# A change to a kernel

A Trainium2 kernel in raw Bass. Each change is traced through the code before it is run; then its result is given, and at the end why.

## The inputs

From the reference program:

~~~python
D_MODEL = 1024
BATCH = 1
SEQ = 256
DEPTH = 2
D_MIX = D_MODEL
RET_HEADS = 4
RET_HEAD_DIM = 128
RET_WIDTH = RET_HEADS * RET_HEAD_DIM
RET_CHUNK = 128
GDN_HEADS = 4
GDN_HEAD_DIM = 128
GDN_WIDTH = GDN_HEADS * GDN_HEAD_DIM
GDN_CHUNK = 64
CONV_K = 5
D_FF = 2816
MEM_LEN = 256
XATTN_HEADS = 4
XATTN_HEAD_DIM = D_MODEL // XATTN_HEADS
ROPE_BASE = 10000.0
NORM_EPS = 1e-6
N_SUBLAYERS = 4
IN_COLS = 4 * RET_WIDTH + 4 * GDN_WIDTH + 4 * GDN_HEADS
IN_SPLITS = (RET_WIDTH, 2 * RET_WIDTH, 3 * RET_WIDTH, 4 * RET_WIDTH,
             4 * RET_WIDTH + 3 * GDN_WIDTH, 4 * RET_WIDTH + 4 * GDN_WIDTH,
             4 * RET_WIDTH + 4 * GDN_WIDTH + 2 * GDN_HEADS)
DEPTH_2 = 1
CHUNK = 64
D_MIX_2 = D_MODEL
N_GROUPS = 4
GW = D_MIX_2 // N_GROUPS
HEAD_DIM = 64
N_HEADS_GROUP = GW // HEAD_DIM
ATTN_LEFT_CHUNKS = 8
N_BAND = ATTN_LEFT_CHUNKS + 1
REL_CLIP = 256
ATTN_SCALE = HEAD_DIM ** -0.5
NEG_INF = -1e30
RWKV_W_RANK = 32
RWKV_A_RANK = 32
RWKV_G_RANK = 64
LRU_CONV = 4
def setup_inputs(seed=0):
    out = dict(first_inputs(seed))
    for name, value in second_inputs(seed + 1).items():
        if name != "x":
            out[name + "_2"] = value
    return out
def setup_inputs(seed=0):
    import zlib
    import numpy as np
    out = dict(_drawn_inputs(seed))
    spreads = {}
    factors = {'gdn_norm': 3.545,
     'norm_mix_post_2': 2.952,
     'norm_mlp_pre_2': 2.791,
     'norm_mlp_post_2': 3.252,
     'attn_rel_bias_2': 5.705,
     'hgrn_norm_2': 5.191,
     'rwkv_w2_2': 4.658,
     'rwkv_a0_2': 5.795,
     'rwkv_ln_w_2': 5.56,
     'rwkv_ln_b_2': 25.096,
     'lru_conv_b_2': 28.24,
     'lru_wa_2': 139.944,
     'lru_ba_2': 200.0,
     'lru_bx_2': 200.0,
     'lru_wx_2': 34.208,
     'lru_lambda_2': 25.224,
     'lru_conv_w_2': 8.0}
    for name, (base, spread) in spreads.items():
        noise = np.random.default_rng([zlib.crc32(name.encode()), seed]).standard_normal(out[name].shape)
        drawn = base * np.exp(spread * noise) if base else spread * noise
        out[name] = __import__('jax').numpy.asarray(drawn.astype(out[name].dtype))
    for name, factor in factors.items():
        out[name] = (out[name] * factor).astype(out[name].dtype)
    return out
~~~

## The kernel

This version passes the check below. Parts that the changes do not touch are left out, as marked.

~~~python
from contextlib import ExitStack
import numpy as np
import concourse.bass as bass
from concourse import mybir
F32 = mybir.dt.float32
F32R = mybir.dt.float32r
I32 = mybir.dt.int32
ALU = mybir.AluOpType
ACT = mybir.ActivationFunctionType
AXX = mybir.AxisListType.X
MUL, ADD, SUB, MAX, MIN = ALU.mult, ALU.add, ALU.subtract, ALU.max, ALU.min
P = 128
TOK = 256
NT = TOK // P
D = 1024
KD = D // P
# ... lines 17 to 21 left out
EPS = 1e-6
# ... lines 23 to 25 left out
class Queue:
    def __init__(self, sem):
        self.sem, self.count, self.steps, self.seen = sem, 0, [], {}
    def wait(self, marks):
        for sem, value in marks:
# ... lines 31 to 33 left out
    def do(self, after, *instructions):
        self.wait(after)
        self.steps += [lambda e, f=f: f() for f in instructions[:-1]]
        self.steps.append(lambda e, f=instructions[-1]: f().then_inc(self.sem, 1))
        self.count += 1
        return (self.sem, self.count)
    def last(self):
        return [(self.sem, self.count)] if self.count else []
    def dma(self, after, sem, total, dst, src):
        self.wait(after)
        self.steps.append(lambda e: e.dma_start(dst, src).then_inc(sem, 16))
# ... lines 45 to 48 left out
def shape_constants():
# ... lines 50 to 54 left out
    for name in ("fwd", "bwd"):
        masks = []
        for b in LEVELS:
            m = (i // (2 * b) == j // (2 * b)) & (i % (2 * b) >= b) & (j % (2 * b) < b)
            masks.append(f(m if name == "fwd" else m.T))
# ... lines 60 to 68 left out
    parts["headcol"] = f(i // 64 == np.arange(2)[None, :])
# ... lines 70 to 74 left out
    at, where = 0, {}
# ... lines 76 to 79 left out
def build(nc, a, out, dbg=None):
    _, const_at = shape_constants()
    with ExitStack() as ctx:
        def sb(name, shape, dt=F32):
            return ctx.enter_context(nc.sbuf_tensor(name, shape, dt))
# ... lines 85 to 87 left out
        V, S, G, T = nc.vector, nc.scalar, nc.gpsimd, nc.tensor
        psum = ctx.enter_context(nc.psum_tensor("psum", [P, 8, 512], F32))
        ring = sb("weight_ring", [P, NSLOT, SLAB])
# ... lines 91 to 93 left out
        x = sb("x", [P, NT, D])
        xnT = sb("xnT", [P, KD, TOK])
        memkT = sb("memkT", [P, KD, TOK])
        memv = sb("memv", [P, NT, D])
        mixT = xnT
        consts = sb("consts", [P, max(e for _, e in const_at.values())])
        gains = sb("gains", [P, 96])
        taps = sb("taps", [P, 120])
        vecs = sb("vecs", [P, 48])
        post_w = sb("post_w", [P, 1, D])
        cosT = sb("cosT", [P, TOK])
        sinT = sb("sinT", [P, TOK])
        ssq = sb("ssq", [P, 4])
        sp_l = sb("softplus_lambda", [P, 2])[:, :]
        lt, lb = sb("lambda_steps", [P, 6]), sb("forget_floor", [P, 8])
        lt, lb = (v[:, :].rearrange("p (a b) -> p a b", b=2) for v in (lt, lb))
        inv_rms = sb("inv_rms", [P, 4])
        softmax_s = sb("softmax_s", [P, 16])
        minus_half = sb("minus_half", [P, 16])
# ... lines 113 to 125 left out
        def carve(*shape):
            n = int(np.prod(shape))
            assert arena_at[0] + n <= ARENA, (arena_at, n)
            v = arena[:, arena_at[0]:arena_at[0] + n]
            arena_at[0] += n
            assert arena_at[0] <= ARENA - keep_tail[0], arena_at
            names = "abcd"[:len(shape)]
            if len(shape) == 1:
                return v
            return v.rearrange(f"p ({' '.join(names)}) -> p {' '.join(names)}",
                               **{names[k]: shape[k] for k in range(1, len(shape))})
        def C(name):
            lo, hi = const_at[name]
            return consts[:, lo:hi]
        ident = C("ident")
# ... lines 141 to 147 left out
        def V_(after, *f):
            return dve.do(after, *f)
        load_sems = {}
        def load(dst, src, after=(), group="setup"):
            if group not in load_sems:
                load_sems[group] = [sem(f"{group}_landed"), 0]
            g = load_sems[group]
            g[1] += 16
            return sp.dma(after, g[0], g[1], dst, src)
        bank_free = [[] for _ in range(8)]
# ... lines 158 to 163 left out
        def slab(src, rows, cols):
# ... lines 165 to 168 left out
            mark = sp.dma(slot_free[s], slot_landed[s], slot_loads[s], view, src)
# ... lines 170 to 174 left out
        def mm(o, l, r, start=True, stop=True):
            return lambda: T.matmul(o, l, r, start=start, stop=stop)
# ... lines 177 to 180 left out
        def project_T(w, c0, srcT, after, banks=(4, 5, 6, 7)):
# ... lines 182 to 188 left out
        def project_N(w, c0, srcT, after, n=256, banks=(4, 5, 6, 7)):
# ... lines 190 to 214 left out
        def split(src, hi, lo, after):
            mh = act.do(after, lambda: S.copy(hi, src))
            return V_([mh], lambda: V.tensor_tensor(lo, src, hi.bitcast(F32), SUB))
        cuts = [0]
        class SplitStream:
# ... lines 220 to 222 left out
            def load(self, n):
                self.loaded = [slab(*source) for source in self.sources[:n]]
# ... lines 225 to 272 left out
        load(x[:, :, :], a["x"][0].rearrange("(t p) d -> p t d", p=P), group="first")
        load(consts[:, 0:P], a["consts"][:, 0:P], group="first")
        flat_rows = lambda v: v.rearrange("a b c -> (a b c)" if len(v.shape) == 3 else "a b -> (a b)").rearrange("(r c) -> r c", c=P)
        r = 0
        for name in ("norm_pre", "mem_norm", "norm_mix_pre_2", "norm_mlp_pre_2"):
            v = flat_rows(a[name])
            first = load(staging[r:r + v.shape[0], :], v, group="first")
            r += v.shape[0]
        half_set = pool.do([], lambda: G.memset(minus_half[:, :], -0.5))
        t0 = pe.do([first], tr(psum[:, 4, 0:96], staging[0:96, :]))
        gains_set = V_([t0], lambda: V.tensor_copy(gains[:, :], psum[:, 4, 0:96]))
        bank_free[4] = [gains_set]
        for q in (pe, act, pool, dve):
            q.wait([first, gains_set, half_set])
# ... lines 287 to 293 stand in the diff
            load(late_staging[0:120, 0, :], a["gdn_conv"].rearrange("l j (r c) -> (l j r) c", c=P))
# ... lines 295 to 301 stand in the diff
                r += v.shape[0]
            vec_at["end"] = r
# ... lines 304 to 311 stand in the diff
            n = vec_at["end"]
            b, free = take()
            t0 = pe.do(free, tr(psum[:, b, 0:120], late_staging[0:120, 0, :]), tr(psum[:, b, 256:256 + n], late_staging[0:n, 1, :]))
            m = V_([t0], lambda: V.tensor_copy(taps[:, :], psum[:, b, 0:120]),
                   lambda: V.tensor_copy(vecs[:, 0:n], psum[:, b, 256:256 + n]))
            bank_free[b] = [m]
            for q in (dve, act):
                q.wait([m])
            yield
            yield from rotary_tables()
            yield from recurrent_constants()
        def vec(name, k=0):
            c = vec_at[name] + k
            return vecs[:, c:c + 1]
        def inverse_root(dst, src, after, scale, eps=EPS, gain=1.0):
# ... lines 327 to 332 stand in the diff
            return root
        def normed_columns(src, scaled, dstT, gain_at, t, root, split_too, banks, held):
            marks = []
            for g in range(2):
                half = slice(512 * g, 512 * g + 512)
                m = act.do([root], lambda half=half: S.mul(scaled[:, t, half], src[:, t, half], inv_rms[:, t:t + 1]))
                b, free = take(banks)
                mt = pe.do([m] + free, *[tr(psum[:, b, P * j:P * j + P],
                                            scaled[:, t, P * (4 * g + j):P * (4 * g + j + 1)]) for j in range(4)])
                c = gain_at + 4 * g
                piece = dstT[:, 4 * g:4 * g + 4, P * t:P * t + P]
                mv = V_([mt] + held, lambda b=b, piece=piece, c=c: V.tensor_tensor(
                    piece, psum[:, b, :].rearrange("p (j n) -> p j n", j=4),
                    gains[:, c:c + 4].unsqueeze(2).to_broadcast([P, 4, P]), MUL))
                bank_free[b] = [mv]
                marks.append((g, piece, mv))
            ready = []
            for g, piece, mv in marks:
                if split_too:
                    hi, lo = (x_hl[:, i, 4 * g:4 * g + 4, P * t:P * t + P] for i in range(2))
                    mh = act.do([mv] + held, lambda hi=hi, piece=piece: S.copy(hi, piece))
# ... lines 354 to 356 left out
        def norm_T(src, dstT, gain_at, scaled, after, split_too=False, banks=(4, 5, 6, 7)):
            roots = [normed_rows(src, scaled, t, after[t]) for t in range(NT)]
            ready = [normed_columns(src, scaled, dstT, gain_at, t, roots[t], split_too, banks, []) for t in range(NT)]
            return [ready[0][0], ready[1][0]], [ready[0][1], ready[1][1]]
        def recurrent_constants():
            lam = vecs[:, vec_at["lru_lambda_2"]:vec_at["lru_lambda_2"] + 2]
            e_, z_, q_ = lt[:, 0], lt[:, 1], lt[:, 2]
            ml = act.do([], lambda: S.activation(e_, lam, ACT.Abs))
            ml = act.do([ml], lambda: S.activation(e_, e_, ACT.Exp, scale=-1.0))
            ml = V_([ml], lambda: V.tensor_scalar(z_, e_, 2.0, None, ADD))
            ml = V_([ml], lambda: V.reciprocal(z_, z_))
# ... lines 368 to 380 left out
            lgt = vecs[:, vec_at["hgrn_lb_logits_2"]:vec_at["hgrn_lb_logits_2"] + 2]
            m = V_([], lambda: V.tensor_tensor(lb[:, 0], lgt, lgt, SUB))
            m = act.do([m], lambda: S.activation(lb[:, 0], lb[:, 0], ACT.Exp))
            m = V_([m], lambda: V.reciprocal(lb[:, 1], lb[:, 0]))
# ... lines 385 to 388 left out
        def rotary_tables():
# ... lines 390 to 393 left out
            m = V_([m], lambda: V.tensor_scalar(ang, ang, C("freq"), None, MUL))
# ... lines 395 to 406 left out
        def load_post(src, k):
            return load(post_w[:, k, :], src.partition_broadcast(P), x_marks[0] + x_marks[1], group="post_gain")
        normed = [None]
        def residual(done, wmark, half, following_norm, held=()):
# ... lines 411 to 415 left out
            def length(t):
                m = act.do([done[t]] + held, lambda: S.activation(sc[t], h[t], ACT.Square, accum_out=ssq[:, t:t + 1]))
                return inverse_root(inv_rms[:, t:t + 1], ssq[:, t:t + 1], [m], 1.0 / D, gain=half)
            def add(t, root):
                ma = V_([root, wmark], lambda: V.scalar_tensor_tensor(sc[t][:, 0], h[t][:, 0], inv_rms[:, t:t + 1], w[:, 0], MUL, MUL))
                mp = pool.do([ma], lambda: G.tensor_tensor(x[:, t, 0:512], x[:, t, 0:512], stage_scratch[:, t, 0:512], ADD))
# ... lines 422 to 437 left out
        def dump(name, tile, marks):
            if dbg and name in dbg:
                load(dbg[name], tile, marks + dve.last() + act.last() + pool.last() + pe.last(), group="dump")
# ... lines 441 to 449 left out
        def ffn(stream, post_src, following_norm, aside=iter(())):
# ... lines 451 to 458 left out
            for i in range(n_groups):
# ... lines 460 to 474 left out
                for j, (b, m) in enumerate(evac):
                    ma = act.do([m] + h32_read[j], lambda b=b, j=j: S.activation(silu[:, j, :], psum[:, b, 0:256], ACT.Silu))
# ... lines 477 to 498 left out
        def inverses(systems, size, per, masks, levels, fill, LM, W, taken, banks):
# ... lines 500 to 504 left out
            eye = ident[0:p, 0:p].unsqueeze(1).to_broadcast([p, per, size])
# ... lines 506 to 508 left out
            for n in range(len(levels)):
                last = n == len(levels) - 1
                for s, st in enumerate(state):
                    mk = C(masks[s])[0:p, P * n:P * n + size].unsqueeze(1).to_broadcast([p, per, size])
                    lmm = pool.do(st["lm"] + lm_read[s], lambda s=s, st=st, mk=mk: G.tensor_tensor(
# ... lines 514 to 525 left out
                    st["w"] = act.do([m] + st["w_read"], lambda s=s, bv=bv: S.copy(W[0:p, s], bv))
# ... lines 527 to 530 left out
                for s, st in enumerate(state):
                    b2, b2v, free2 = bank()
                    m2 = pe.do([st["w"]] + free2 + st["x"], *[mm(b2v[:, h, :], st["X"][:, h, :], W[0:p, s, h, :]) for h in range(per)])
                    st["w_read"] = [m2]
# ... lines 535 to 538 left out
                    st["xt"] = [V_([m2], lambda st=st, b2v=b2v: V.tensor_tensor(st["XT"], st["XT"], b2v, SUB))]
# ... lines 540 to 545 left out
        def softplus(dst, src, scratch, after):
            m = act.do(after, lambda: S.activation(scratch, src, ACT.Abs))
            m = act.do([m], lambda: S.activation(scratch, scratch, ACT.Exp, scale=-1.0))
            m = act.do([m], lambda: S.activation(scratch, scratch, ACT.Ln, bias=1.0))
            return V_([m], lambda: V.scalar_tensor_tensor(dst, src, 0.0, scratch, MAX, ADD))
        WORK8 = tuple(range(8))
        def mixer(l, following):
            stage_start(held)
            w = a["w_in"][l]
            W = 512
            BANKS = (2, 3, 4, 5, 6, 7)
            mix = carve(NT, D)
            ready = normed[0][0] + normed[0][1]
            colN = lambda c0, n=256: project_N(w, c0, xnT, ready, n, banks=BANKS)
            colT = lambda c0: project_T(w, c0, xnT, ready, banks=BANKS)
# ... lines 561 to 567 left out
            m = act.do([m], lambda b=b: S.copy(abT, psum[0:16, b, 0:256]))
# ... lines 569 to 573 left out
            m = V_([m], lambda: V.tensor_tensor(g_a, ab[:, :, 0:8], dtb[:, 8 * l:8 * l + 8].unsqueeze(1).to_broadcast([P, NT, 8]), ADD))
            m = softplus(g, g_a, sp_s, [m])
            gm = V_([m, mea], lambda: V.scalar_tensor_tensor(g, g, -1.0, ea.unsqueeze(1).to_broadcast([P, NT, 8]), MUL, MUL))
            raw = carve(12, TOK + 4)
            qkv = carve(12, TOK)
            zero = pool.do([], lambda: G.memset(raw[:, :, 0:2], 0.0), lambda: G.memset(raw[:, :, TOK + 2:TOK + 4], 0.0))
            silu_done = []
            for i in range(6):
                b, pv, m = colT(4 * W + 256 * i)
                if i == 0:
                    mload = load(memv[:, :, :], a["mem"][0].rearrange("(t p) d -> p t d", p=P), held, group="memory")
                if i == 2:
                    wmark = load_post(a["norm_post"][l, 1], 0)
                m = act.do([m, zero], lambda i=i, pv=pv: S.copy(raw[:, 2 * i:2 * i + 2, 2:TOK + 2], pv))
# ... lines 588 to 591 left out
                for j in range(1, 5):
                    mc = [V_([mc[c - 2 * i]], lambda c=c, j=j, tap=tap: V.scalar_tensor_tensor(
# ... lines 594 to 599 left out
                silu_done.append(act.do([mc], lambda i=i: S.activation(qkv[:, 2 * i:2 * i + 2, :], qkv[:, 2 * i:2 * i + 2, :], ACT.Silu)))
# ... lines 601 to 617 left out
            for i in range(4):
# ... lines 619 to 623 left out
                pv = psum[:, b, :].rearrange("p (a b) -> p a b", a=2)
# ... lines 625 to 660 left out
            L, X, XT = carve(4, 4, P), carve(4, 4, P), carve(4, 4, P)
# ... lines 662 to 667 left out
            for c, (d, t) in enumerate(combos):
# ... lines 669 to 673 left out
                m2 = V_([m1], *[lambda h=h, c=c, bv=bv: V.tensor_scalar(dec[:, 1, h, :], bv[:, h, :], Gn[:, c, h:h + 1], 0.0, SUB, MIN) for h in range(4)])
# ... lines 675 to 712 left out
            def rotary(i):
                src, rot_s = qr[:, 2 * i:2 * i + 2, :], pt_ring[i % 2]
                b, free = take(BANKS)
                pv = psum[:, b, :].rearrange("p (a b) -> p a b", a=2)
                m = pe.do([r_marks[("r", i)]] + free, mm(psum[:, b, :], C("rotate"), src.rearrange("p a b -> p (a b)")))
                ms = V_([m] + ret["pt"][i % 2], lambda: V.tensor_tensor(rot_s, pv, sinT[:, :].unsqueeze(1).to_broadcast([P, 2, TOK]), MUL))
# ... lines 719 to 741 left out
            def retained(t):
# ... lines 743 to 746 left out
                m = V_(ret["o"] + before, lambda: V.tensor_reduce(mu, bv, AXX, ADD))
                m = V_([m], lambda: V.tensor_scalar(mu, mu, 1.0 / HD, None, MUL))
                mc = V_([m] + ret["decay"][0] + ret["decay"][1], lambda: V.tensor_tensor(o, bv, bc(mu), SUB))
                bank_free[t] = [mc]
                ms = act.do([mc] + ret["pt"][0] + before, lambda: S.activation(sq_r, o, ACT.Square))
                mr = V_([ms], lambda: V.tensor_reduce(var, sq_r, AXX, ADD))
                mr = inverse_root(var, var, [mr], 1.0 / HD)
                m = V_([mr], lambda: V.tensor_tensor(o, o, bc(var), MUL))
                m = pool.do([m, r_marks[("g", 0)], r_marks[("g", 1)]], lambda: G.tensor_tensor(ret_o[:, t], ret_o[:, t], rg[:, t, :], MUL))
                ret["ln"] = [m]
            fills = [] + mem_jobs
            for i in range(4):
                fills.append(lambda i=i: keep(*colT(256 * i), qr[:, 2 * i:2 * i + 2, :], ("r", i)))
            for i in range(2):
                fills.append(lambda i=i: keep(*colN(2 * W + 256 * i), rv[:, :, 256 * i:256 * i + 256], ("v", i)))
                fills += [lambda i=i: rotary(2 * i), lambda i=i: rotary(2 * i + 1)]
            for i in range(2):
                fills.append(lambda i=i: keep(*colN(3 * W + 256 * i), rg[:, :, 256 * i:256 * i + 256], ("g", i), ACT.Silu))
                fills += [lambda i=i: retain(2 * i), lambda i=i: retain(2 * i + 1)]
            for i in range(2):
                fills.append(lambda i=i: keep(*colN(7 * W + 256 * i), z[:, :, 256 * i:256 * i + 256], ("z", i), ACT.Silu))
                fills.append(lambda i=i: retained(i))
            z_ready = []
            def gain_z():
                for t in range(NT):
                    zt = z[:, t, :].rearrange("p (h n) -> p h n", h=4)
                    z_ready.append(pool.do([r_marks[("z", 0)], r_marks[("z", 1)]], lambda zt=zt: G.tensor_tensor(
                        zt, zt, gnw[:, P * l:P * l + P].unsqueeze(1).to_broadcast([P, 4, P]), MUL)))
# ... lines 775 to 781 left out
            xts = inverses([(L[:, c], X[:, c], XT[:, c], [lmarks[c]]) for c in range(4)], P, 4,
                           ["fwd", "fwd", "bwd", "bwd"], LEVELS, fill,
# ... lines 784 to 789 left out
            out_step, out_finish = project_out(a["w_out"][l], mixT)
            retained_T = to_T(ret_o, mixT, ret["ln"], range(4))
# ... lines 792 to 794 left out
            for c, (d, t) in enumerate(combos):
# ... lines 796 to 801 left out
                if t != first[d]:
# ... lines 803 to 805 left out
                    m = act.do([m], lambda c=c, bv2=bv2: S.copy(wT[:, c], bv2))
# ... lines 807 to 811 left out
            for d in range(2):
# ... lines 813 to 817 left out
                m = act.do([m] + list(kbm.values()) + list(ktm.values()), lambda d=d, bv=bv: S.copy(state[:, d], bv))
# ... lines 819 to 828 left out
            for t in range(NT):
# ... lines 830 to 840 left out
                ms = act.do([m] + list(wm.values()), lambda sq=sq, bv=bv: S.activation(sq, bv, ACT.Square))
                mr = V_([ms], lambda sq=sq, t=t: V.tensor_reduce(r4[:, t], sq, AXX, ADD))
                mr = inverse_root(r4[:, t], r4[:, t], [mr], 1.0 / HD)
# ... lines 844 to 849 left out
            mixed = to_T(mix[:, :, W:2 * W], mixT, mix_marks, range(4, 8))
            arena_free = everything()
            done = out_finish(mixed)
# ... lines 853 to 857 left out
        def to_T(src, dstT, after, tiles=range(KD), banks=(4, 5, 6, 7)):
            marks = []
            tiles = list(tiles)
            for t in range(NT):
                for g in range(0, len(tiles), 4):
                    n = min(4, len(tiles) - g)
                    b, free = take(banks)
                    m = pe.do((after[t] if isinstance(after[0], list) else after) + free, *[tr(psum[:, b, P * j:P * j + P], src[:, t, P * (g + j):P * (g + j + 1)]) for j in range(n)])
                    m = V_([m], lambda b=b, g=g, t=t, n=n: V.tensor_copy(
                        dstT[:, tiles[g]:tiles[g] + n, P * t:P * t + P], psum[:, b, 0:P * n].rearrange("p (j n) -> p j n", j=n)))
                    bank_free[b] = [m]
                    marks.append(m)
            return marks
        def cross_sources(l):
            return [columns(a["xattn_q"][l], 256 * i) for i in range(4)] + [rows(a["xattn_o"][l], 2 * i) for i in range(4)]
        def cross(l, stream):
# ... lines 874 to 879 left out
            def query(i):
                b, pv, m = split_project_T(stream, ready)
                m = act.do([m] + ready[0] + ready[1], lambda: S.copy(qT[:, 2 * i:2 * i + 2, :], pv))
# ... lines 883 to 886 left out
            scale = 256 ** -0.5
            def weigh(h):
# ... lines 889 to 891 left out
                pv = psum[:, b, :].rearrange("p (t m) -> p t m", t=2)
                m = V_([m], lambda: V.tensor_reduce(top[:, h], pv, AXX, MAX))
                m = V_([m], lambda: V.tensor_scalar(top[:, h], top[:, h], -scale, None, MUL))
                for t in range(NT):
                    m = act.do([m], lambda t=t: S.activation(prob[:, h, t, :], pv[:, t, :], ACT.Exp, bias=top[:, h, t:t + 1],
                                                             scale=scale, accum_out=total[:, h, t:t + 1]))
                bank_free[b] = [m]
                m = V_([m], lambda: V.reciprocal(total[:, h], total[:, h]))
# ... lines 900 to 907 left out
            def attend(h):
# ... lines 909 to 911 left out
                m = act.do([m], lambda: S.copy(oT[:, 2 * h:2 * h + 2, :], psum[:, b, :].rearrange("p (j t) -> p j t", j=2)))
# ... lines 913 to 957 left out
        plan["ffn1", 0].load(3)
# ... lines 959 to 971 left out
        def mixer2(following):
# ... lines 973 to 978 left out
            A0, H0, R0, U0 = 0, 768, 1792, 2688
            ready = normed[0][0] + normed[0][1]
            colT = lambda c0: project_T(w, c0, xnT, ready, banks=WORK8)
            colN = lambda c0: project_N(w, c0, xnT, ready, banks=WORK8)
            def kept(job, dst, fn=None, after=(), **kw):
                b, pv, m = job
                if fn is None:
                    m = act.do([m] + list(after), lambda: S.copy(dst, pv))
                else:
                    m = act.do([m] + list(after), lambda: S.activation(dst, pv, fn, **kw))
                bank_free[b] = [m]
                return m
            def half_sums(src, after, banks=WORK8):
                b, free = take(banks)
                m = pe.do(list(after) + free, mm(psum[:, b, :], C("half"), src))
                return b, psum[:, b, :].rearrange("p (j t) -> p j t", j=2), m
            qa, ka, va = carve(2, TOK), carve(2, TOK), carve(NT, 256)
            marks = {}
            def attention_in():
                b, pv, m = colT(A0)
                marks["q"] = act.do([m], lambda pv=pv: S.mul(qa, pv, 64 ** -0.5))
                bank_free[b] = [marks["q"]]
# ... lines 1001 to 1007 stand in the diff
                b, pv, m = colT(H0 + 256)
                m1 = act.do([m], lambda pv=pv: S.activation(fb, pv, ACT.Sigmoid))
                m2 = act.do([m1], lambda pv=pv: S.activation(kb, pv, ACT.Sigmoid, scale=-1.0))
                bank_free[b] = [m2]
                marks["hf"] = V_([m2], *[lambda j=j: V.tensor_scalar(fb[:, j, :], fb[:, j, :], lb[:, 3, j:j + 1], lb[:, 2, j:j + 1], MUL, ADD) for j in range(2)],
                                 *[lambda j=j: V.tensor_scalar(kb[:, j, :], kb[:, j, :], lb[:, 3, j:j + 1], None, MUL) for j in range(2)])
# ... lines 1014 to 1020 stand in the diff
            pm = []
            for i in range(3):
                pm.append(kept(colT(R0 + 256 * i), pc[:, 2 * i:2 * i + 2, 1:TOK + 1]))
            s, wv, landed = slab(*columns(w, R0 + 768, P))
            b, free = take(WORK8)
            m = pe.do([landed] + free + ready, *[mm(psum[:, b, 0:256], wv[:, k, :], xnT[:, k, :], k == 0, k == KD - 1) for k in range(KD)])
            slot_free[s] = [m]
            m = act.do([m], lambda b=b: S.copy(pc[:, 6, 1:TOK + 1], psum[:, b, 0:256]))
            bank_free[b] = [m]
            pm.append(m)
# ... lines 1031 to 1034 left out
            for h in range(4):
                load(reach[:, h, :], bass.AP(rb.tensor, h * 513 + 1, [[1, P], [1, 384]]), group="small2")
            lora = C("bwd")[:, 512:768]
            load(lora[0:32, :], a["rwkv_w2_2"][0], group="small2")
            load(lora[32:64, :], a["rwkv_a2_2"][0], group="small2")
            load(lora[64:128, :], a["rwkv_g2_2"][0], group="small2")
            gate_w = carve(2, 2, P)
            zm = pool.do([], lambda: G.memset(gate_w, 0.0))
            for k, name in enumerate(("lru_wa_2", "lru_wx_2")):
                for n in range(4):
                    small2 = load(gate_w[64 * (n % 2):64 * (n % 2) + 64, k, n // 2, 64 * (n % 2):64 * (n % 2) + 64],
# ... lines 1046 to 1048 left out
            xm = V_([m], *[lambda k=k: V.scalar_tensor_tensor(xs[:, k, :], xs[:, k, :], vec("rwkv_mu_2", k), pc[:, k, 1:TOK + 1], MUL, ADD)
# ... lines 1050 to 1053 left out
            kk, k2, t1 = carve(2, TOK), carve(2, TOK), carve(2, TOK)
            flat = lambda v: v.rearrange("p j t -> p (j t)")
            m = V_([xm], *[lambda j=j: V.tensor_scalar(kk[:, j, :], kT0[:, j, :], vec("rwkv_k_k_2", j), None, MUL) for j in range(2)])
            m2 = V_([m], lambda: V.tensor_tensor(t1, kk, kk, MUL))
            b, pv, m2 = half_sums(flat(t1), [m2])
            m2 = act.do([m2], lambda pv=pv: S.activation(t1, pv, ACT.Sqrt))
            bank_free[b] = [m2]
            m2 = V_([m2], lambda: V.tensor_scalar(t1, t1, 1e-12, None, MAX))
            m2 = V_([m2], lambda: V.reciprocal(t1, t1))
            kkm = V_([m2], lambda: V.tensor_tensor(kk, kk, t1, MUL))
            lw, aT, gT = carve(2, TOK), carve(2, TOK), carve(2, TOK)
# ... lines 1065 to 1070 left out
            m = act.do([ml], *[lambda j=j, b=b: S.activation(lw[:, j, :], psum[:, b, 256 * j:256 * j + 256], ACT.Sigmoid, bias=vec("rwkv_w0_2", j)) for j in range(2)])
            bank_free[b] = [m]
            lwm = V_([m], lambda: V.tensor_scalar(lw, lw, -float(np.exp(-0.5)), None, MUL))
            (b, ml) = banks3[1]
            am = act.do([ml], *[lambda j=j, b=b: S.activation(aT[:, j, :], psum[:, b, 256 * j:256 * j + 256], ACT.Sigmoid, bias=vec("rwkv_a0_2", j)) for j in range(2)])
            bank_free[b] = [am]
            (b, ml) = banks3[2]
            gm = act.do([ml], lambda b=b: S.copy(gT, psum[:, b, :].rearrange("p (j t) -> p j t", j=2)))
            bank_free[b] = [gm]
            recurrence_query()
            m = V_([am], *[lambda j=j: V.tensor_scalar(k2[:, j, :], aT[:, j, :], 1.0, vec("rwkv_k_a_2", j), SUB, MUL) for j in range(2)])
# ... lines 1082 to 1084 left out
            cum, ecum, eneg, eprev = carve(2, TOK), carve(2, TOK), carve(2, TOK), carve(2, TOK)
            cm = V_([lwm], *[lambda j=j: V.tensor_tensor_scan(cum[:, j, :], C("resets"), lw[:, j, :], 0.0, MUL, ADD) for j in range(2)])
            m = V_([cm], lambda: V.tensor_tensor(eprev, cum, lw, SUB))
            e1 = act.do([cm], lambda: S.activation(ecum, cum, ACT.Exp))
            e2 = act.do([cm], lambda: S.activation(eneg, cum, ACT.Exp, scale=-1.0))
            e3 = act.do([m], lambda: S.activation(eprev, eprev, ACT.Exp))
            alpha, betaT, khat, rhat = eprev, carve(2, TOK), carve(2, TOK), carve(2, TOK)
            alm = pool.do([e3, kkm], lambda: G.tensor_tensor(alpha, eprev, kk, MUL))
            m = pool.do([kkm, am, e2], lambda: G.tensor_tensor(betaT, kk, aT, MUL))
            btm = pool.do([m], lambda: G.tensor_tensor(betaT, betaT, eneg, MUL))
            khm = pool.do([k2m, e2], lambda: G.tensor_tensor(khat, k2, eneg, MUL))
            rhm = pool.do([e1, xm], lambda: G.tensor_tensor(rhat, rT, ecum, MUL))
            natb, natk, natv = carve(4, 256), carve(4, 256), carve(4, 256)
            natm = []
            for src, dst, dep, sign in ((betaT, natb, btm, -1.0), (khat, natk, khm, 1.0), (vT, natv, xm, 1.0)):
                for half in range(2):
                    b, free = take(WORK8)
                    m = pe.do([dep] + free, *[tr(psum[0:64, b, 256 * c + P * j:256 * c + P * j + P],
                                                 src[:, j, 128 * half + 64 * c:128 * half + 64 * c + 64]) for c in range(2) for j in range(2)])
                    m = act.do([m], lambda dst=dst, half=half, b=b, sign=sign: S.mul(
                        dst[0:64, 2 * half:2 * half + 2, :], psum[0:64, b, :].rearrange("p (c n) -> p c n", c=2), sign))
# ... lines 1106 to 1110 left out
            for s2 in range(2):
                for key, left, right, dst, mask in (("L", alpha, betaT, Lr, None), ("A", khat, alpha, Ak, "before"),
                                                    ("B", betaT, rhat, Rb, "upto"), ("K", khat, rhat, Rk, "upto")):
                    for e in range(2):
# ... lines 1115 to 1119 left out
                                                                for n in range(4)])
                        o = dst[0:64, s2].rearrange("p (n e) s -> p e n s", e=2)[:, e]
                        if mask is None:
                            m = act.do([m], lambda o=o, bv=bv: S.copy(o, bv))
                        else:
                            m = V_([m], lambda o=o, bv=bv, mask=mask: V.tensor_tensor(
                                o, bv, C(mask)[0:64, 0:64].unsqueeze(1).to_broadcast([64, 4, 64]), MUL))
                        bank_free[b] = [m]
                        if key == "B":
                            m = pool.do([m], lambda o=o: G.tensor_scalar(o, o, -1.0, None, MUL))
# ... lines 1130 to 1136 stand in the diff
                b, free = take(WORK8)
                ops = [mm(psum[:, b, 0:128], qa[hb:hb + 64, j, 0:128], ka[hb:hb + 64, j, 0:128], True, False),
                       mm(psum[:, b, 0:128], C("flip"), reach[:, h, 128:256], False, True),
                       mm(psum[:, b, 128:384], qa[hb:hb + 64, j, 128:256], ka[hb:hb + 64, j, :], True, False),
                       mm(psum[:, b, 128:384], C("flip"), reach[:, h, 0:256], False, True)]
                m = pe.do([marks["q"], marks["k"], small2] + free, *ops)
                yield
                m = V_([m], lambda b=b: V.tensor_tensor(psum[:, b, 64:128], psum[:, b, 64:128], C("barred"), ADD),
                       lambda b=b: V.tensor_tensor(psum[:, b, 320:384], psum[:, b, 320:384], C("barred"), ADD))
                m = V_([m], lambda b=b: V.tensor_reduce(top[:, h, 0:1], psum[:, b, 0:128], AXX, MAX),
                       lambda b=b: V.tensor_reduce(top[:, h, 1:2], psum[:, b, 128:384], AXX, MAX))
# ... lines 1148 to 1153 left out
                mr = V_([m], lambda: V.reciprocal(total[:, h], total[:, h]))
# ... lines 1155 to 1157 left out
                m = act.do([m], lambda b=b: S.copy(PTa[:, h], psum[:, b, 0:384].rearrange("p (a b) -> p a b", a=3)))
# ... lines 1159 to 1161 left out
                m = pe.do([m, marks["v"]] + free, mm(psum[:, b, 0:64], PTa[:, h, 0, :], va[:, 0, 64 * h:64 * h + 64]),
                          *[mm(psum[:, b, 64:128], PTa[:, h, 1 + k, :], va[:, k, 64 * h:64 * h + 64], k == 0, k == 1) for k in range(2)])
                m = V_([m, mr], *[lambda b=b, t=t: V.tensor_scalar(ya[:, t, 64 * h:64 * h + 64], psum[:, b, 64 * t:64 * t + 64],
                                                                  total[:, h, t:t + 1], None, MUL) for t in range(2)])
                bank_free[b] = [m]
                marks[("ya", h)] = m
                yield
            xd, conv = carve(2, TOK + 3), kT0
            gr, gi, yd = (shaped(v, 2) for v in (C("ahead"), C("behind"), C("bwd")[:, 0:512]))
            def lru():
                z0 = pool.do([], lambda: G.memset(xd[:, :, 0:3], 0.0))
                m = kept(colT(U0), xd[:, :, 3:TOK + 3])
                yield
                mg = kept(colT(U0 + 256), yd, ACT.Gelu_apprx_tanh)
                for j in range(2):
                    mc = V_([m, z0, k2m], lambda j=j: V.tensor_scalar(conv[:, j, :], xd[:, j, 0:TOK], vec("lru_conv_w_2", j),
                                                                 vec("lru_conv_b_2", j), MUL, ADD))
                    for n in range(1, 4):
                        mc = V_([mc], lambda j=j, n=n: V.scalar_tensor_tensor(conv[:, j, :], xd[:, j, n:n + TOK],
                                                                              vec("lru_conv_w_2", 2 * n + j), conv[:, j, :], MUL, ADD))
                yield
                for k, dst, name in ((0, gr, "lru_ba_2"), (1, gi, "lru_bx_2")):
                    b, free = take(WORK8)
                    m = pe.do([mc, small2] + free, *[mm(psum[:, b, 256 * j:256 * j + 256], gate_w[:, k, j, :], conv[:, j, :]) for j in range(2)])
                    m = act.do([m], *[lambda j=j, b=b, dst=dst, name=name: S.activation(
                        dst[:, j, :], psum[:, b, 256 * j:256 * j + 256], ACT.Sigmoid, bias=vec(name, j)) for j in range(2)])
# ... lines 1188 to 1190 left out
                mi = pool.do([m, mc], lambda: G.tensor_tensor(gi, gi, conv, MUL))
                th, aa = conv, xd[:, :, 0:TOK]
                m1 = act.do([mu_, mi], lambda: S.activation(th, gr, ACT.Tanh))
                m2 = act.do([mu_, mc], lambda: S.activation(aa, gr, ACT.Exp, scale=-1.0))
                m3 = pool.do([m2], lambda: G.tensor_tensor(gr, aa, aa, MUL))
                yield
                m3 = V_([m3, m1], lambda: V.scalar_tensor_tensor(th, gr, 1.0, th, ADD, MUL))
                m3 = act.do([m3], lambda: S.activation(th, th, ACT.Sqrt))
                m3 = pool.do([m3], lambda: G.tensor_tensor(gi, gi, th, MUL))
                m3 = V_([m3, m2], *[lambda j=j: V.tensor_tensor_scan(gr[:, j, :], aa[:, j, :], gi[:, j, :], 0.0, MUL, ADD) for j in range(2)])
                marks["yd"] = V_([m3, mg], lambda: V.tensor_tensor(yd, yd, gr, MUL))
# ... lines 1202 to 1219 left out
            xts = inverses([(Lr[0:64, s_], Xr[0:64, s_], XTr[0:64, s_], pair_m["L"][2 * s_:2 * s_ + 2]) for s_ in range(2)],
                           64, 8, ["fwd", "fwd"], LEVELS[:6], fill, LMr, Wr, [], WORK8)
# ... lines 1222 to 1226 left out
            stm = pool.do([], lambda: G.memset(ST, 0.0))
            avm = []
            for c in range(4):
                b, free = take((0, 1))
                m = pe.do(pair_m["A"] + natm + free, *[mm(psum[0:64, b, 64 * h:64 * h + 64], Ak[0:64, c // 2, 4 * (c % 2) + h, :], natv[0:64, c, 64 * h:64 * h + 64]) for h in range(4)])
                m = act.do([m] + inverted, lambda c=c, b=b: S.copy(av[0:64, c, :], psum[0:64, b, 0:256]))
# ... lines 1233 to 1235 left out
            def rwkv_chunk(c):
# ... lines 1237 to 1245 left out
                ms = V_([m], lambda c=c, b=b: V.tensor_copy(sa[0:64, c, :], psum[0:64, b, 0:256]))
                bank_free[b] = [ms]
                yield
                if c < 3:
                    b, free = take((2, 3))
                    m = pe.do([ms] + natm + free, *[op for j in range(2) for op in (
# ... lines 1252 to 1260 left out
                my = pe.do([ms, rw_m["st"]] + pair_m["B"] + pair_m["K"] + free2, *ops)
                mq = act.do([my], lambda c=c, b2=b2: S.copy(yn[0:64, c, :], psum[0:64, b2, 0:256]))
# ... lines 1263 to 1265 left out
                if c < 3:
                    m = V_([m, my], lambda b=b: V.tensor_tensor(ST, psum[:, b, 0:256].rearrange("p (j n) -> p j n", j=2), ST, ADD))
                    bank_free[b] = [m]
                    rw_m["st"] = V_([m], *[lambda j=j, c=c: V.scalar_tensor_tensor(ST[:, j, :], ST[:, j, :], ecum[:, j, 64 * c + 63:64 * c + 64],
                                                                                  C("half"), MUL, MUL) for j in range(2)])
                yield
            scratch = [reach.rearrange("p a b -> p (a b)"), PTa.rearrange("p a b c -> p (a b c)")]
            NB, NZ, LAG = 2, 3, 2
            pair = lambda v, n: [v[:, 512 * k:512 * k + 512] for k in range(n)]
            add_b, st_b, z_b = pair(scratch[0], 2), [scratch[0][:, 1024:1536], flat(aT)], pair(scratch[1], 3)
            attended = [marks[("ya", h)] for h in range(4)] + [btm, k2m]
            z_read = [attended for _ in range(NZ)]
            s_read = [attended for _ in range(NB)]
            a_read = [attended for _ in range(NB)]
            yb_bank = 7
            exact = w_hl[:, NHL - 1, 1, SLAB - 1280:]
# ... lines 1282 to 1288 stand in the diff
            fz = V_([marks["hf"]], lambda: V.memset(fb[:, :, 0:1], 0.0))
            for v in range(64 + LAG):
                if v < 64:
                    b = 4 + v % 3
                    free = bank_free[b]
                    pick = picks[v % 2]
                    mp = act.do(pick_read[v % 2], lambda v=v, pick=pick: S.copy(
                        pick.rearrange("p (h k) -> p h k", h=2), ident.rearrange("p (h v) -> p h v", h=2)[:, :, v:v + 1].to_broadcast([P, 2, 64])))
                    mi = pe.do([mp, ib_cut] + free, mm(psum[:, b, :], pick, ib_hl[0], True, False), mm(psum[:, b, :], pick, ib_hl[1], False, True))
                    pick_read[v % 2] = [mi]
                    k, kz = v % NB, v % NZ
                    ma = V_([mi, marks["hf"]] + a_read[k], lambda k=k, b=b: V.tensor_tensor(add_b[k], flat(kb), psum[:, b, :], MUL))
                    ms = V_([ma, fz] + s_read[k], lambda k=k: V.tensor_tensor_scan(st_b[k], flat(fb), add_b[k], 0.0, MUL, ADD))
                    a_read[k] = [ms]
                    mz = pool.do([ms, marks["hq"]] + z_read[kz], lambda k=k, kz=kz: G.tensor_tensor(z_b[kz], st_b[k], flat(qb), MUL))
                    s_read[k] = [mz]
                    zm_[v] = mz
# ... lines 1306 to 1313 stand in the diff
                if v == 50:
                    for _ in chunk_steps:
                        pass
                    m1 = act.do([marks["yd"]], lambda: S.copy(mixT[:, 6:8, :], yd))
                    early = to_T(ya, mixT, [marks[("ya", h)] for h in range(4)], (0, 1), (0, 1))
# ... lines 1319 to 1335 stand in the diff
            m = act.do([m, e1, e2], lambda b=b: S.copy(yT, psum[:, b, :].rearrange("p (j t) -> p j t", j=2)))
            bank_free[b] = [m]
            b, pv, ms = half_sums(flat(yT), [m], (4, 5, 6))
            m = V_([ms, m], lambda pv=pv: V.scalar_tensor_tensor(yT, pv, -1.0 / 64, yT, MUL, ADD))
# ... lines 1340 to 1349 stand in the diff
            b, pv, ms = half_sums(flat(t1), [ms], (4, 5, 6))
            ms = V_([ms], lambda pv=pv: V.tensor_tensor(t1, pv, vT, MUL))
# ... lines 1352 to 1358 stand in the diff
                hl_free[k] = arena_free
            following.ahead(3)
            held[:] = everything()
            residual(done, wmark, 1.0, (88, True), arena_free)
        def relu2_mlp(stream):
            stage_start(held)
            stream.ahead(3)
            wmark = load_post(a["norm_mlp_post_2"][0], 0)
            scaled = carve(NT, D)
            n_groups = MLP // 256
# ... lines 1369 to 1372 left out
            for i in range(n_groups):
                b, pv, m = split_project_T(stream, ready)
                hv, g = h32[:, i % 2], i % NH
                m = act.do([m] + (h_ready[i - 2:i - 1] if i > 1 else []), lambda hv=hv, pv=pv: S.activation(hv, pv, ACT.Relu))
# ... lines 1377 to 1424 left out
~~~

## The check

Each version is built for the chip and then run in the instruction-level simulator with its race detector on. The run must end, and the outputs must be finite and agree with the reference within bounds. A version can fail by a data race, a semaphore race, a deadlock, NaN or inf, wrong values, a read of memory that it has not written, or a refusal by the build. The simulator fills memory that was never written with NaN and refuses most reads of bytes that still belong to an earlier tile. The race detector takes semaphore waits and drains, with what follows from them, as order. Queue order serves between TensorE's matmuls and transposes, except in the row-tile case below; on another engine it does not order a compute instruction's write after an earlier compute instruction's read, whatever the distance. It also counts as data races, when nothing orders them, two engines on one PSUM bank and 32-partition quadrant, reads included; two matmuls from different row tiles of one tiling mode into one bank and quadrant; and two Pool instructions in which different Q7 cores both read or both write the same 16 partitions, the cores being counted from each operand's start partition. A wait on an engine's compute instruction covers its earlier compute instructions. Most reads of SBUF or PSUM bytes last written under another tensor's name are refused, padding included.

## Change 1, to the kernel above

~~~diff
--- before.py
+++ after.py
@@ -287,7 +287,7 @@
         vec_at = {}
         posi = sb("posi", [P, TOK], I32)
         lg, alog, dtb = sb("lg", [P, 16]), sb("alog", [P, 16]), sb("dtb", [P, 16])
-        gnw, hgn = sb("gnw", [P, 2 * P]), sb("hgn", [P, 256])
+        gnw = sb("gnw", [P, 2 * P])
         late_staging = memv[:, 0, 0:256].rearrange("p (a b) -> p a b", a=2)
         def late_loads():
             load(consts[:, P:], a["consts"][:, P:])
@@ -295,7 +295,7 @@
             r = 0
             for name in ("rwkv_mu_2", "rwkv_w0_2", "rwkv_a0_2", "rwkv_k_k_2", "rwkv_k_a_2", "rwkv_r_k_2",
                          "rwkv_ln_w_2", "rwkv_ln_b_2", "lru_conv_w_2", "lru_conv_b_2", "lru_ba_2",
-                         "lru_bx_2", "lru_lambda_2", "hgrn_lb_logits_2"):
+                         "lru_bx_2", "lru_lambda_2", "hgrn_lb_logits_2", "hgrn_norm_2"):
                 v = flat_rows(a[name])
                 load(late_staging[r:r + v.shape[0], 1, :], v)
                 vec_at[name] = r
@@ -304,8 +304,7 @@
             load(posi[:, :], a["positions"].partition_broadcast(P))
             for dst, name in ((lg, "ret_log_gamma"), (alog, "gdn_a_log"), (dtb, "gdn_dt_bias")):
                 load(dst[:, :], a[name].rearrange("l d h -> (l d h)").partition_broadcast(P))
-            load(gnw[:, :], a["gdn_norm"].rearrange("l d -> (l d)").partition_broadcast(P))
-            return load(hgn[:, :], a["hgrn_norm_2"].rearrange("l d -> (l d)").partition_broadcast(P))
+            return load(gnw[:, :], a["gdn_norm"].rearrange("l d -> (l d)").partition_broadcast(P))
         def late_setup(landed):
             for q in (pe, dve, act, pool):
                 q.wait([landed])
@@ -327,6 +326,9 @@
             p, n = dst.shape
             m = V_(after, lambda: V.tensor_scalar(dst, src, scale / gain ** 2, eps / gain ** 2, MUL, ADD))
             return pool.do([m], lambda: G.tensor_tensor(dst, dst, minus_half[0:p, 0:n], ALU.pow))
+        def inverse_root_wide(dst, src, after, scale, eps):
+            m = V_(after, lambda: V.tensor_scalar(dst, src, scale, eps, MUL, ADD))
+            return pool.do([m], lambda: G.tensor_tensor(dst, dst, minus_half[:, 0:1].to_broadcast([P, 512]), ALU.pow))
         def normed_rows(src, scaled, t, after):
             m = act.do(after, lambda: S.activation(scaled[:, t, :], src[:, t, :], ACT.Square, accum_out=ssq[:, t:t + 1]))
             root = inverse_root(inv_rms[:, t:t + 1], ssq[:, t:t + 1], [m], 1.0 / D)
@@ -1001,7 +1003,7 @@
                 marks["k"] = kept(colT(A0 + 256), ka)
                 marks["v"] = kept(colN(A0 + 512), va)
             qb, fb, ib, kb = carve(2, TOK), carve(2, TOK), carve(2, TOK), carve(2, TOK)
-            gbn = carve(NT, 256)
+            gbT = carve(2, TOK)
             def recurrence_query():
                 marks["hq"] = kept(colT(H0), qb, ACT.Silu)
             def recurrence_gates():
@@ -1014,7 +1016,7 @@
             def recurrence_values():
                 marks["hi"] = kept(colT(H0 + 512), ib)
             def recurrence_gate():
-                marks["hg"] = kept(colN(H0 + 768), gbn, ACT.Silu)
+                marks["hg"] = kept(colT(H0 + 768), gbT, ACT.Silu)
             pc = carve(7, TOK + 1)
             xs = carve(7, TOK)
             zc = pool.do([], lambda: G.memset(pc[:, :, 0:1], 0.0))
@@ -1130,7 +1132,7 @@
                         pair_m[key].append(m)
             prob = shaped(pc.rearrange("p a b -> p (a b)")[:, 0:1536], 4, 3)
             PTa = carve(4, 3, P)
-            ya, yb = carve(NT, 256), eneg
+            ya = carve(NT, 256)
             top, total = carve(4, 2), carve(4, 2)
             def attention_head(h):
                 hb, j = 64 * (h % 2), h // 2
@@ -1282,7 +1284,9 @@
             ib_hl, picks = [exact[:, 0:512], exact[:, 512:1024]], [exact[:, 1024:1152], exact[:, 1152:1280]]
             ib_cut = split(flat(ib), *ib_hl, [marks["hi"]])
             pick_read = [[], []]
-            yv = psum[:, yb_bank, :].rearrange("p (t j v h) -> p t j v h", t=2, j=2, h=2)
+            strip = C("fwd")[:, 0:192]
+            strip_clear = pool.do([], lambda: G.memset(strip, 0.0))
+            strip_set = V_([strip_clear], *[lambda e=e: V.tensor_copy(strip[:, 64 + 64 * e:65 + 64 * e], C("headcol")[:, e:e + 1]) for e in range(2)])
             yb_free = list(bank_free[yb_bank])
             chunk_steps = (None for c in range(4) for _ in rwkv_chunk(c))
             zm_ = {}
@@ -1306,8 +1310,7 @@
                     bank_free[b] = [ma]
                 if v >= LAG:
                     n = v - LAG
-                    my = pe.do([zm_[n]] + yb_free, *[mm(yv[:, t, j, n, :], z_b[n % NZ][:, 256 * j + P * t:256 * j + P * t + P], C("headcol"))
-                                                     for j in range(2) for t in range(2)])
+                    my = pe.do([zm_[n], strip_set] + yb_free, mm(psum[:, yb_bank, :], strip[:, 64 - n:192 - n], z_b[n % NZ], n == 0, n == 63))
                     z_read[n % NZ] = [my]
                 if v % 2:
                     next(chunk_steps, None)
@@ -1319,17 +1322,16 @@
                     out_step, out_finish = project_out(a["w_out_2"][0], mixT, (0, 3, 1, 2))
                 if v in (52, 56):
                     out_step(v // 56, early + [m1])
-            ybh = yb.rearrange("p t (h v) -> p t h v", h=4)
-            sq4, r8 = lw.rearrange("p t (h v) -> p t h v", h=4), carve(NT, 4)
-            src = psum[:, yb_bank, :].rearrange("p (t j v h) -> p t j h v", t=2, j=2, h=2)
-            m = act.do([my], *[lambda t=t, j=j: S.copy(ybh[:, t, 2 * j:2 * j + 2, :], src[:, t, j]) for t in range(2) for j in range(2)])
-            bank_free[yb_bank] = [m]
-            m2 = act.do([m], lambda: S.activation(sq4, ybh, ACT.Square))
-            m2 = V_([m2], lambda: V.tensor_reduce(r8, sq4, AXX, ADD))
-            m2 = inverse_root(r8.rearrange("p t h -> p (t h)"), r8.rearrange("p t h -> p (t h)"), [m2], 1.0 / 64)
-            m = V_([m2], lambda: V.tensor_tensor(ybh, ybh, r8.unsqueeze(3).to_broadcast([P, NT, 4, 64]), MUL))
-            m = V_([m], lambda: V.tensor_tensor(yb, yb, hgn[:, :].unsqueeze(1).to_broadcast([P, NT, 256]), MUL))
-            ybm = V_([m, marks["hg"]], lambda: V.tensor_tensor(yb, yb, gbn, MUL))
+            sq_b, gained = scratch[1][:, 0:512], flat(gbT)
+            ygt = V_([marks["hg"]], *[lambda j=j: V.tensor_scalar(gbT[:, j, :], gbT[:, j, :], vec("hgrn_norm_2", j), None, MUL) for j in range(2)])
+            m = act.do([my], lambda: S.activation(sq_b, psum[:, yb_bank, :], ACT.Square))
+            b, pv, m = half_sums(sq_b, [m], (4, 5, 6))
+            m2 = inverse_root_wide(sq_b, psum[:, b, :], [m], 1.0 / 64, EPS)
+            bank_free[b] = [m2]
+            m2 = V_([m2, ygt], lambda: V.tensor_tensor(sq_b, sq_b, gained, MUL))
+            ybm = V_([m2, my], lambda: V.tensor_tensor(mixT[:, 2:4, :], psum[:, yb_bank, :].rearrange("p (j t) -> p j t", j=2),
+                                                       sq_b.rearrange("p (j t) -> p j t", j=2), MUL))
+            bank_free[yb_bank] = [ybm]
             yT = cum
             b, free = take((4, 5, 6))
             m = pe.do(rw_m["y"] + free, *[tr(psum[:, b, 256 * j + 64 * c:256 * j + 64 * c + 64], yn[0:64, c, P * j:P * j + P]) for j in range(2) for c in range(4)])
@@ -1340,10 +1342,8 @@
             bank_free[b] = [m]
             ms = act.do([m], lambda: S.activation(t1, yT, ACT.Square))
             b, pv, ms = half_sums(flat(t1), [ms], (4, 5, 6))
-            ms = V_([ms], lambda pv=pv: V.tensor_scalar(t1, pv, 1.0 / 64, 64 * 1e-5, MUL, ADD))
+            ms = inverse_root_wide(flat(t1), psum[:, b, :], [ms], 1.0 / 64, 64 * 1e-5)
             bank_free[b] = [ms]
-            ms = act.do([ms], lambda: S.activation(t1, t1, ACT.Sqrt))
-            ms = V_([ms], lambda: V.reciprocal(t1, t1))
             m = V_([m, ms], lambda: V.tensor_tensor(yT, yT, t1, MUL))
             m = V_([m], *[lambda j=j: V.tensor_scalar(yT[:, j, :], yT[:, j, :], vec("rwkv_ln_w_2", j), vec("rwkv_ln_b_2", j), MUL, ADD) for j in range(2)])
             ms = V_([m], *[lambda j=j: V.scalar_tensor_tensor(t1[:, j, :], rT[:, j, :], vec("rwkv_r_k_2", j), k2[:, j, :], MUL, MUL) for j in range(2)])
@@ -1352,7 +1352,7 @@
             bank_free[b] = [ms]
             m = V_([ms], lambda: V.tensor_tensor(yT, yT, t1, ADD))
             m = V_([m, gm], lambda: V.tensor_tensor(mixT[:, 4:6, :], yT, gT, MUL))
-            mixed = [m] + to_T(yb, mixT, [ybm], (2, 3))
+            mixed = [m, ybm]
             arena_free = everything()
             done = out_finish(mixed)
             for k in range(NHL):
~~~

### Trace

1. Hunks in order.
- H1: `hgn` is removed from SBUF.
- H2: `hgrn_norm_2` joins the staged vectors in `late_staging[:, 1, :]`; `vec_at["end"]` grows.
- H3: the "setup" group loses one load; the returned mark comes from the `gnw` load.
- H4: new `inverse_root_wide`: a VectorE `tensor_scalar`, then a Pool `pow` with a broadcast `minus_half[:, 0:1]`.
- H5, H6: `gbn` becomes `gbT` (2 x 256), filled by `colT`.
- H7: the alias `yb = eneg` goes.
- H8: `strip = C("fwd")[:, 0:192]`, Pool memset with no wait, two VectorE copies from `headcol`.
- H9: one matmul per step into all of bank 7, accumulating over n = 0..63.
- H10: new head norm on `sq_b`, banks 7 and 4..6, writing `mixT[:, 2:4]`.
- H11: the RWKV norm uses `inverse_root_wide` on `t1`.
- H12: `mixed = [m, ybm]`, without `to_T`.

2. H2, H3. `hgn` was [P, 256], so the vector has 256 elements, 2 rows of 128. Do the rows fit `vecs` [P, 48]? `xs = carve(7, TOK)` gives `rwkv_mu_2` 7 rows; seven RWKV vectors give 14; `lru_conv_w_2` 8; four LRU vectors 8. That is 37. The logits are read as 2 columns; at 2 or 4 rows the new end is 41 or 43, under 48. After the transpose, `vec("hgrn_norm_2", j)` holds channel 128j + p on partition p. `g[1] += 16` counts every load, so the returned total still equals all setup loads; no partial count is waited on in the printed code.

3. H8, contents. `headcol[p, e] = (p // 64 == e)`. The copies write column 64 (e = 0) and column 128 (e = 1). The two copies touch different columns and both wait on `strip_clear`, so every byte of 0:192 is written before `strip_set`.

4. H9, indices. lhsT is `strip[:, 64-n:192-n]`, 128 columns. n = 0: 64:192, ones at output rows 0 and 64. n = 30: 34:162, rows 30 and 94. n = 63: 1:129, rows 63 and 127. Output partition 64e + n receives the sum over partitions of head e, for all 512 columns (j, t). The old code put the same sum at token t, channel (2j + h)·64 + n. The new layout is its transpose: channel 128j + p. `start` is n == 0 only and covers the whole bank on 128 partitions; other rows add zeros. Other banks in the loop are 4 + v % 3, (0, 1) and (2, 3) as printed. The output is 512 fp32, one bank. `z_read[n % NZ] = [my]` still guards the reuse of `z_b`.

5. H8, the memset. Who read `C("fwd")[:, 0:192]` before? `inverses` with `["fwd", "fwd"]`: `mk = C(masks[s])[0:64, P*n:P*n+64]`; levels 0 and 1 are columns 0:64 and 128:192, inside the strip. The printed reader is `pool.do(st["lm"] + lm_read[s], ... G.tensor_tensor(`, on the same engine as the memset. The check states that queue order on Pool does not order a write after an earlier read. `strip_clear = pool.do([], ...)` adds no wait of its own. The question is whether Pool has already waited on something downstream of those reads.

6. Earlier Pool waits. The levels run n = 0..5 in order, and the Pool instruction for level n begins with `wait(st["lm"] + lm_read[s])`. The `LM` buffer is one per system s and is rewritten at each level, so the passing code must hold level n + 1 until the reader of level n's product is done, and that reader waited on level n's Pool instruction. The lines that assign `lm_read` (514 to 525) are left out. With six levels, the waits at levels 2 to 5 follow from completion of levels 0 and 1 for both systems. Waits stay in force on the queue, and the detector takes what follows from them as order. Only level 5's read (columns 640:704) may be uncovered, and it lies outside 0:192. The first mixer's reads of "fwd" lie in earlier stages, behind Pool's `residual` waits. The hazard closes on the `lm_read[s]` wait. No printed line uses "fwd" afterwards.

7. H10, `sq_b = scratch[1][:, 0:512]` equals `z_b[0]`. Its last Pool write is v = 63 (63 % 3 = 0), its last reader is the matmul n = 63, which is `my`. `act.do([my], Square)` therefore follows both. The operand is a PSUM read by ScalarE into SBUF, legal.

8. `half_sums(sq_b, [m], (4, 5, 6))` multiplies by `C("half")`, used the same way for 64-channel sums at `kk`; the scale 1/64 and `EPS` match the removed `inverse_root(..., 1.0 / 64)`. The bank waits on `free`, the last `ma`. VectorE then overwrites `sq_b` after `[m]`, the matmul that read it. `bank_free[b] = [m2]` is the Pool mark, downstream of the VectorE read.

9. The Pool `pow`. All operands are SBUF, 128 partitions from partition 0, so each Q7 core keeps its own 16 partitions. `minus_half` is set by `half_set`, which Pool waits on at setup. A zero-step Pool input appears in `gain_z` and `inverses` on a middle dimension; here it is the last one. The Trainium skill does not say that this is refused; the operand starts aligned and steps partitions through dim 0. `dst` shape [P, 512] matches: `flat(t1)` is 2 x 256.

10. Bank 7 readers. ScalarE reads it at Square; VectorE reads it at `ybm`. The chain Square, `half_sums`, `tensor_scalar`, `pow`, `m2`, `ybm` orders them. `ybm` has one PSUM input, as the Trainium skill's page "PSUM — Partial Sum Buffer" requires of VectorE.

11. `ygt`. It waits on `marks["hg"]` and scales `gbT` in place; `vecs` was waited on by `dve` in `late_setup`. The product waits `[m2, ygt]`. `gbT` has 512 elements like `gbn`, and `colT` yields [P, 2, 256] as for `qb`. Result: y · rstd · gain · silu(g), as before.

12. `ybm` writes `mixT[:, 2:4]`, and `mixT = xnT`. Are the projections that read `xnT` finished? `ybm` waits on `my`, a TensorE instruction issued after every `colT`/`colN` (their marks are consumed earlier), and a wait covers earlier instructions. The early `out_step` calls, with order (0, 3, 1, 2), belong to tiles 0:2 and 6:8 and also precede `my`. Other engines' use of `xnT` stood equally before the old VectorE copies of `to_T`.

13. Removed waits. The old block wrote `eneg` and `lw`; those writes vanish. The `yT = cum` copy keeps `[m, e1, e2]`; its order after the VectorE read of `cum` comes through `rw_m["y"]`, `rhm` on Pool after the wait on `e3`. `out_finish(mixed)` waits on both VectorE writers.

14. H11. VectorE overwrites `t1` after the matmul that read it; `pow` of −0.5 on var/64 + 64e-5, positive, equals the old sqrt and reciprocal. `yT * t1` waits on `ms`. The later write of `t1` waits on `m`, downstream of that read.

15. Weighing. Indices, PSUM flags and bank order hold. The riskiest new access is the unwaited `G.memset(strip, 0.0)` over masks that Pool read; the `lm_read[s]` wait of later levels closes it. Residual risks are the last-dimension broadcast on Pool and readers of "fwd" in omitted lines. The forecast is a pass.

Verdict before the run: it passes the check (chance of passing: 70 in 100).

### Result

The version passed the check.

## Why change 1 passed

A near version failed with a data race:

~~~text
RaceCondition: Serialization hazard (Pool instruction with Q7 core 0 writing SBUF partitions 64-79 then Pool instruction with Q7 core 4 writing SBUF partitions 64-79): the earlier instruction is Pool instruction #211 and engine Pool is only synchronized with Pool instructions through #209 when the current instruction issues; two Q7 cores both reading, or both writing, the same 16 SBUF partitions at the same time can corrupt data and hang the Pool engine (seen on trn2 hardware). Make the Pool engine wait for the earlier instruction's completion before it issues the current one.
Earlier instruction:
[cut]
~~~

From that version to this one:

~~~diff
--- before.py
+++ after.py
@@ -1287,6 +1287,5 @@
             strip = C("fwd")[:, 0:192]
             strip_clear = pool.do([], lambda: G.memset(strip, 0.0))
-            strip_set = pool.do([strip_clear], lambda: G.memset(strip[0:64, 64:65], 1.0),
-                                lambda: G.memset(strip[64:128, 128:129], 1.0))
+            strip_set = V_([strip_clear], *[lambda e=e: V.tensor_copy(strip[:, 64 + 64 * e:65 + 64 * e], C("headcol")[:, e:e + 1]) for e in range(2)])
             yb_free = list(bank_free[yb_bank])
             chunk_steps = (None for c in range(4) for _ in rwkv_chunk(c))
~~~

The easiest place to break was the filling of `strip`. In the near version one `pool.do([strip_clear], ...)` held `G.memset(strip[0:64, 64:65], 1.0)` and `G.memset(strip[64:128, 128:129], 1.0)`. These two write different partitions, 0-63 and 64-127, so they are not the pair that the message reports.

The deciding rule comes from the check and the message: two Pool instructions may not have different Q7 cores both writing the same 16 partitions unordered, and cores are counted from the operand's start partition. The memset starting at partition 64 puts core 0 on partitions 64-79, likely #211. The next Pool instruction, likely `G.tensor_tensor(z_b[kz], st_b[k], flat(qb), MUL)`, starts at partition 0 and puts core 4 there. Pool had waited on `strip_clear`, likely #209, in `pool.do([strip_clear], ...)`. The waits `[ms, marks["hq"]] + z_read[kz]` at v = 0 do not reach `strip_set`, which only TensorE waits on, first at v = 2. Disjoint columns do not help. The hazard is real on trn2.

This version moves the ones to VectorE: `strip_set = V_([strip_clear], ... V.tensor_copy(..., C("headcol")[:, e:e + 1]))`. The Pool instructions that the change adds, `G.memset(strip, 0.0)` and the `pow`, span 128 partitions from partition 0, so each core keeps the same partitions as in neighbours that start at 0. `pe.do([zm_[n], strip_set] + yb_free, ...)` orders the matmul after the copies. A run on a chip: not run.

The trace in hindsight. The forecast was right. Steps 3 and 4 (`strip` filled by VectorE, indices, `start` at n == 0) and step 9 (Pool operands from partition 0) carried it. Step 9's core check was made for the `pow` and not for `G.memset(strip, 0.0)` against its Pool neighbours. Step 6 rested on the left-out assignments of `lm_read`; step 2 inferred row counts; steps 12 and 13 rested on the left-out `project_out` and `rw_m["y"]`. The pass settles, for the simulator, the last-dimension broadcast on Pool, the unwaited memset over `C("fwd")`, and the fit in `vecs`.

To carry over. When a change adds a Pool instruction on a partition sub-range, count the Q7 cores from each operand's start partition and compare with the Pool instructions before and after it; different cores writing the same 16 partitions need a wait or an explicit drain even on disjoint columns.
